# A change to a kernel

A Trainium2 kernel in raw Bass. Each change is traced through the code before it is run; then its result is given, and at the end why.

## The inputs

From the reference program:

~~~python
D_MODEL = 1024
BATCH = 1
SEQ = 512
DEPTH = 2
DEC_BATCH = 8
DEC_SEQ = 8
PAST_LEN = 4096
PAGE_SIZE = 128
H_RET = 4
DK_RET = D_MODEL // 8
DV_RET = D_MODEL // 4
D_RET_QK = H_RET * DK_RET
D_RET_V = H_RET * DV_RET
RET_CHUNK = 128
ROPE_BASE = 10000.0
D_LRU = D_MODEL
N_LRU_BLOCKS = 8
LRU_BLOCK = D_LRU // N_LRU_BLOCKS
CONV_W = 4
RG_C = 8.0
D_FF = 4 * D_MODEL
NORM_EPS = 1e-6
GN_EPS = 1e-5
D_IN = 2 * D_RET_QK + 2 * D_RET_V + 2 * D_LRU + 2 * D_MODEL
kernel_name = 'hybrid_retention_rglru_adaln_step'
_drawn_inputs = setup_inputs
def setup_inputs(seed: int = 0) -> dict:
    key = jax.random.key(seed)
    ks = jax.random.split(key, 32)
    f32 = jnp.float32
    def nrm(k, shape, scale):
        return jax.random.normal(k, shape, f32) * scale
    u = jax.random.uniform(ks[20], (DEPTH, D_LRU), f32, 0.9, 0.999)
    a0 = u ** (1.0 / RG_C)
    lru_lambda = jnp.log(a0) - jnp.log1p(-a0)
    return {
        'x_prompt': nrm(ks[0], (BATCH, SEQ, D_MODEL), 1.0),
        'x_sample': nrm(ks[1], (DEC_BATCH, DEC_SEQ, D_MODEL), 1.0),
        'c_prompt': nrm(ks[2], (BATCH, D_MODEL), 1.0),
        'c_sample': nrm(ks[3], (DEC_BATCH, D_MODEL), 1.0),
        'state_ret': nrm(ks[4], (DEPTH, DEC_BATCH, H_RET, DK_RET, DV_RET), 0.5),
        'state_lru': nrm(ks[5], (DEPTH, DEC_BATCH, D_LRU), 0.5),
        'state_conv': nrm(ks[6], (DEPTH, DEC_BATCH, CONV_W - 1, D_LRU), 1.0),
        'w_ada': nrm(ks[7], (DEPTH, D_MODEL, 6 * D_MODEL), 0.5 * D_MODEL ** -0.5),
        'b_ada': nrm(ks[8], (DEPTH, 6 * D_MODEL), 0.01),
        'norm1_g': 1.0 + nrm(ks[9], (DEPTH, D_MODEL), 0.02),
        'norm2_g': 1.0 + nrm(ks[10], (DEPTH, D_MODEL), 0.02),
        'w_in': nrm(ks[11], (DEPTH, D_MODEL, D_IN), D_MODEL ** -0.5),
        'w_proj_ret': nrm(ks[12], (DEPTH, D_RET_V, D_MODEL), D_RET_V ** -0.5),
        'w_proj_lru': nrm(ks[13], (DEPTH, D_LRU, D_MODEL), D_LRU ** -0.5),
        'w_out': nrm(ks[14], (DEPTH, D_MODEL, D_MODEL), D_MODEL ** -0.5),
        'conv_w': nrm(ks[15], (DEPTH, CONV_W, D_LRU), CONV_W ** -0.5),
        'conv_b': nrm(ks[16], (DEPTH, D_LRU), 0.01),
        'w_rg_a': nrm(ks[17], (DEPTH, N_LRU_BLOCKS, LRU_BLOCK, LRU_BLOCK), LRU_BLOCK ** -0.5),
        'b_rg_a': nrm(ks[18], (DEPTH, D_LRU), 0.01),
        'w_rg_x': nrm(ks[19], (DEPTH, N_LRU_BLOCKS, LRU_BLOCK, LRU_BLOCK), LRU_BLOCK ** -0.5),
        'b_rg_x': nrm(ks[21], (DEPTH, D_LRU), 0.01),
        'lru_lambda': lru_lambda,
        'w_mlp1': nrm(ks[22], (DEPTH, D_MODEL, D_FF), D_MODEL ** -0.5),
        'w_mlp2': nrm(ks[23], (DEPTH, D_FF, D_MODEL), D_FF ** -0.5),
        'final_g': 1.0 + nrm(ks[24], (D_MODEL,), 0.02),
    }
def setup_inputs(seed=0):
    import zlib
    import numpy as np
    out = dict(_drawn_inputs(seed))
    spreads = {}
    factors = {'norm2_g': 4.523, 'b_rg_a': 38.392, 'b_rg_x': 8.0, 'final_g': 8.224}
    for name, (base, spread) in spreads.items():
        noise = np.random.default_rng([zlib.crc32(name.encode()), seed]).standard_normal(out[name].shape)
        drawn = base * np.exp(spread * noise) if base else spread * noise
        out[name] = __import__('jax').numpy.asarray(drawn.astype(out[name].dtype))
    for name, factor in factors.items():
        out[name] = (out[name] * factor).astype(out[name].dtype)
    return out
~~~

## The kernel

This version passes the check below. Parts that the changes do not touch are left out, as marked.

~~~python
from contextlib import ExitStack
import numpy as np
import concourse.bass as bass
from concourse import mybir
F32 = mybir.dt.float32
F32R = mybir.dt.float32r
ALU = mybir.AluOpType
ACT = mybir.ActivationFunctionType
DM, SEQ, DEPTH, DB, DS, PAST = 1024, 512, 2, 8, 8, 4096
HEADS, DK, DV, CHUNK = 4, 128, 256, 128
GELU_CUBE = 0.044715
NORM_EPS, GN_EPS, DEC_W = 1e-6, 1e-5, 4
KT = DM // 128
COLS = 32
HALVES = 64
HALF_P, HALF_S = SEQ // 2, DB * DS // 2
HALF = HALF_P + HALF_S
TOK = 2 * HALF
GROUPS = 1 + DB
# ... lines 20 to 27 left out
NB_S = DB * DS
# ... lines 29 to 31 left out
AT_Q, AT_K, AT_V = 0, 4, 8
AT_MA, AT_G, AT_XL, AT_GL, _, AT_MB, AT_LRU, AT_OUT = (16 + 8 * n for n in range(8))
AT_MLP = AT_OUT + 8
QUARTERS = 4
LAYER_TILES = AT_MLP + QUARTERS * 16
# ... lines 37 to 39 left out
for _name, _w in (("ident", 128), ("mean", 128), ("strips", 96), ("pick", 128), ("cos", TOK), ("sin", TOK), ("qdec", HEADS * (CHUNK + DS)), ("mask", HEADS * CHUNK),
                  ("mask_s", HEADS * NB_S), ("kdm", HEADS * DB // 2), ("kdec", HEADS), ("cdec", HEADS),
# ... lines 42 to 47 left out
class Chain:
    def __init__(self, eng, sem, base):
        self.eng, self.sem, self.base, self.n = eng, sem, base, 0
    def link(self, ins, carry=None):
        self.n += 1
        ins.then_inc(self.sem, 1)
        self.eng.wait_ge(self.sem, self.base + self.n)
        if carry is not None:
# ... lines 56 to 63 stand in the diff
    return tile[:, :, HALF_P:HALF]
def build(nc, stream, ada_in, x_in, c_in, small_in, fg_in, h0_in, conv_in, wrg_in, state_in, const_in,
          y_out, ret_p_out, lru_out, conv_out, ret_s_out):
    ctx = ExitStack()
    with ctx:
        at = [(nc.sbuf_base + 31) // 32 * 32]
        def place(name, shape, dt=F32, offset=None):
            size = int(np.prod(shape[1:])) * 4
            if offset is None:
                offset = at[0]
                at[0] += (size + 31) // 32 * 32
                assert at[0] <= nc.sbuf_usable_end, (name, at[0])
            t = nc.alloc_sbuf_tensor_at(name, shape, dt, offset=offset)
            offs[name] = offset
            return t
        offs = {}
        raw = place("raw", [128, 4, 1024])
        weight_h = place("weight_h", [128, 2, 1024], F32R)
        weight_l = place("weight_l", [128, 2, 1024], F32R)
        x = place("x", [128, KT, TOK])
        h_hi = place("h_hi", [128, KT, TOK], F32R)
        h_lo = place("h_lo", [128, KT, TOK], F32R)
# ... lines 86 to 89 left out
        o_t = place("o_t", [128, KT, TOK], F32, offs["b_hi"])
        tmp = place("tmp", [128, 8, TOK])
        side = place("side", [128, 2, 672])
        v_tok = place("v_tok", [128, SEQ // 128, DM], F32, offs["tmp"])
        v_s = place("v_s", [128, DM], F32, offs["side"])
        lo = offs["b_lo"]
        ada_raw = [place(f"ada_raw{n}", [128, 1024], F32, offs["mix"] + n * 4096) for n in range(4)]
        ada_row = place("ada_row", [128, 512], F32, offs["mix"] + 4 * 4096)
        two_raw = [place(f"two_raw{n}", [128, 1024], F32, at_byte) for n, at_byte in
                   enumerate([offs["qk"] + 2 * TOK * 4 + q * 4096 for q in range(3)] + [offs["side"]])]
        first_raw = [ada_raw] + [[place(f"first_raw{g}_{q}", [128, 1024], F32, offs[home] + q * 4096) for q in range(4)]
                                 for g, home in ((1, "b_hi"), (2, "b_lo"), (3, "h_lo"))]
        x_part = place("x_part", [128, 2, NB_S], F32, offs["side"] + 4096)
        on_p = place("on_p", [128, 2, DV], F32, offs["tmp"] + 4 * 4096)
        p_m = place("p_m", [128, 2, CHUNK], F32, lo + 8192)
        kd_p = place("kd_p", [128, 2, DK], F32, lo + 9216)
        k_st = place("k_st", [128, 2, 2, CHUNK], F32, lo + 10240)
# ... lines 107 to 112 stand in the diff
        o_lo = place("o_lo", [128, KT, TOK], F32R, offs["tmp"])
        lru_t = place("lru_t", [128, 8, TOK], F32, lo)
        s_p = place("s_p", [128, 2, DV], F32, offs["taps"])
        kd_s = place("kd_s", [128, DB // 2, DK], F32, offs["taps"])
# ... lines 117 to 123 left out
        ada = place("ada", [128, 6 * KT, GROUPS])
# ... lines 125 to 148 left out
        ident, mean_w, strips, pick = cst("ident"), cst("mean"), cst("strips"), cst("pick")
        acc = [ctx.enter_context(nc.psum_tensor(f"acc{n}", [128, 2, 512], F32)) for n in range(2)]
        misc = ctx.enter_context(nc.psum_tensor("misc", [128, 4, 512], F32))
        def sem(name):
            return ctx.enter_context(nc.semaphore(name))
        raw_loaded = [sem(f"raw_loaded{n}") for n in range(4)]
        h_split, l_split, tile_done, acc_free = sem("h_split"), sem("l_split"), sem("tile_done"), sem("acc_free")
# ... lines 156 to 161 left out
        first_loaded = [ada_loaded] + [[sem(f"first_loaded{g}_{n}") for n in range(4)] for g in range(1, ADA_PROLOGUE)]
        two_loaded = [sem(f"two_loaded{n}") for n in range(4)]
        ada_used, ada_copied = sem("ada_used"), sem("ada_copied")
# ... lines 165 to 171 stand in the diff
        on_ready, on_turned, o_t_ready, ret_p_stored = sem("on_ready"), sem("on_turned"), sem("o_t_ready"), sem("ret_p_stored")
        state_loaded, state_stored = [sem(f"state_loaded{n}") for n in range(2)], [sem(f"state_stored{n}") for n in range(2)]
        s_stage_ready, s_scores_ready, s_masked_ready = sem("s_stage_ready"), sem("s_scores_ready"), sem("s_masked_ready")
        s_o_ready, s_update_ready, s_state_ready = sem("s_o_ready"), sem("s_update_ready"), sem("s_state_ready")
        s_mv_ready, s_gstd_ready, s_chain, s_on_ready = sem("s_mv_ready"), sem("s_gstd_ready"), sem("s_chain"), sem("s_on_ready")
        s_turned, s_o_t_ready = sem("s_turned"), sem("s_o_t_ready")
# ... lines 178 to 181 left out
        gates_ready, gates_read, r_ready, a_ready, e_ready, e_root = sem("gates_ready"), sem("gates_read"), sem("r_ready"), sem("a_ready"), sem("e_ready"), sem("e_root")
# ... lines 183 to 189 left out
        scaled, s_scaled, spread, spread_kept = sem("scaled"), sem("s_scaled"), sem("spread"), sem("spread_kept")
        c_cleared, strip_ready, hist_ready = sem("c_cleared"), sem("strip_ready"), sem("hist_ready")
        def carry(eng):
# ... lines 193 to 199 stand in the diff
        std, rstd = qk[:, 0, 0:HALF], qk[:, 0, HALF:TOK]
# ... lines 201 to 206 stand in the diff
            return rows[:, :, 1:GROUPS].rearrange("p k (a b) -> p k a b", a=2).unsqueeze(4).to_broadcast([128, KT, 2, DB // 2, DS])
        def column(tile, m):
            return tile[:, m:m + 1, 0:1].rearrange("p o a -> p (o a)")
# ... lines 210 to 215 left out
        def _(sp):
            def load(t, slot):
                sp.dma_start(raw[:, slot, :], stream[bass.ds(t, 1)].rearrange("o p n -> (o p) n")).then_inc(raw_loaded[slot], 16)
            def load_range(lay, first, count):
                with sp.Fori(0, count // 4) as i:
                    for j in range(4):
                        sp.wait_ge(l_split, lay * LAYER_TILES + i * 4 + (first + j + 1))
                        load(lay * LAYER_TILES + i * 4 + (first + j + 4), j)
            def load_ada(n, before):
                for j in range(4):
                    sp.wait_ge(ada_used, before * 4 + j + 1)
                    sp.dma_start(ada_raw[j][:], ada_in[n * 4 + j]).then_inc(ada_loaded[j], 16)
            def load_first(n):
                for j in range(4):
                    sp.dma_start(first_raw[n][j][:], ada_in[(n + 2) % ADA_PROLOGUE * 4 + j]).then_inc(first_loaded[n][j], 16)
            def load_two(n):
                for j in range(4):
# ... lines 233 to 238 stand in the diff
            for t in (2, 3):
                load(t, t)
            sp.dma_start(const[:, NFIRST:NCONST], const_in[:, NFIRST:NCONST]).then_inc(tables_loaded, 16)
            for lay in range(DEPTH):
                if lay == 0:
                    for t in range(AT_MA):
                        load_step(lay, t)
                        if t % 2 == 1 and t < 13:
# ... lines 247 to 253 stand in the diff
                load_ada(n, n - 1 - lay)
                load_two(n + 1)
                load_range(lay, AT_OUT + 4, 4)
                if lay == 0:
                    for qt in range(QUARTERS):
                        for t in range(16):
                            sp.wait_ge(l_split, qt * 16 + (AT_MLP + t + 1))
# ... lines 261 to 268 left out
            for m in range(0, KT, 2):
                sp.wait_ge(y_done if m < 6 else y_rest, m + 1 if m < 6 else m - 5)
                sp.dma_start(y_out[:, m, :], tmp[:, m, :]).then_inc(stored, 16)
        @block.scalar
        def _(act):
# ... lines 274 to 276 left out
            act.dma_start(tmp[:, 0, 0:KT * GROUPS], c_in).then_inc(c_loaded, 16)
# ... lines 278 to 280 left out
            for t in range(2):
                act.dma_start(raw[:, t, :], stream[t]).then_inc(raw_loaded[t], 16)
# ... lines 283 to 290 left out
            A(e_neg, tmp[:, 3, 0:16], ACT.Exp, scale=-1.0).then_inc(setup_act, 1)
            for dst, src in [(fg[:], fg_in), (lru_c[:], h0_in), (conv_c[:], conv_in)]:
                act.dma_start(dst, src).then_inc(params_loaded, 16)
            for t in range(2):
                act.dma_start(wrg[:, t, :], wrg_in[t]).then_inc(wrg_loaded[t], 16)
            def split_h(lay, off, i, j):
                act.wait_ge(tile_done, lay * LAYER_TILES + i * 4 + (off + j + 1))
                act.wait_ge(raw_loaded[(j + 2) % 4], lay * (LAYER_TILES * 4) + i * 16 + 16 * (off // 4 + (j + 2) // 4 + 1))
                A(weight_h[:, j % 2, :], raw[:, (j + 2) % 4, :], ACT.Copy).then_inc(h_split, 1)
            def copied(lay, off, i, j):
                act.wait_ge(acc_free, lay * LAYER_TILES + i * 4 + (off + j + 3))
# ... lines 302 to 305 left out
            def ada_row_out(p):
                act.wait_ge(ada_used, p * 8 + 8)
                A(ada_row[:], misc[:, 2 + p % 2, :], ACT.Copy).then_inc(ada_copied, 1)
            def ada_sum_out(p):
# ... lines 310 to 312 left out
                A(ada_sum[:].rearrange("p (g q) c -> p g q c", g=2), pair[:, :, :, 0:GROUPS], ACT.Copy).then_inc(ada_out_ready, 1)
# ... lines 314 to 316 left out
            def norm_std(n):
                act.wait_ge(mean_ready, n + 1)
                A(std, misc[:, 0, 0:HALF], ACT.Sqrt, bias=eps_n[:]).then_inc(std_ready, 1)
            def scale_tile(m, scale):
                A(prompt(one(tmp, m)), prompt(one(x, m)), ACT.Identity, scale=column(scale, m)).then_inc(scaled, 1)
            def load_root_table():
                A(gstd[:, 0:1], eps_n[:], ACT.Sqrt)
            def high(n, shift_at):
                for m in range(KT):
                    act.wait_ge(xn_ready, n * 9 + (m + 2 if n and m else m + 1))
# ... lines 327 to 333 stand in the diff
                norm_std(n)
                ada_row_out(pair)
                ada_sum_out(pair)
                high(n, shift_at)
            for lay in range(DEPTH):
# ... lines 339 to 361 left out
                        elif t % 4 == 1:
                            ada_sum_out(p)
                for t in range(AT_V):
# ... lines 365 to 375 stand in the diff
                    A(dst, misc[:, 3, :].rearrange("p (c d) -> p c d", c=4), ACT.Copy).then_inc(o_t_ready, 1)
                def store_state(i):
                    act.wait_ge(s_ready, lay * 8 + (i * 4 + 4) + 1)
                    act.dma_start(ret_p_out[bass.ds(lay * 4 + i * 2, 2)].rearrange("h p n -> p h n"), s_p[:]).then_inc(ret_p_stored, 16)
                def load_state(i, e):
                    act.wait_ge(state_stored[e], lay * 32 + i * 16 + 1)
# ... lines 382 to 384 left out
                for t in range(8):
                    i, c = t // 4, t % 4
                    n = lay * 8 + t
                    if t == 4:
                        split_h(lay, AT_MA, zero, t)
# ... lines 390 to 394 left out
                    A(one(mix, zero + t), one(mix, zero + t), ACT.Sigmoid).then_inc(ma_ready, 1)
# ... lines 396 to 401 left out
                def round_gated(m):
                    act.wait_ge(g_gated, lay * 8 + m + 1)
                    A(one(b_hi, m), one(tmp, m), ACT.Copy).then_inc(g_rounded, 1)
                for i in range(2):
                    for j in range(4):
# ... lines 407 to 415 left out
                        A(one(tmp, zero + m), acc[j % 2][:, :, 0:HALF], ACT.Sigmoid).then_inc(g_sig, 1)
# ... lines 417 to 422 left out
                        else:
# ... lines 424 to 427 left out
                            last.then_inc(s_o_t_ready, 1)
                            act.wait_ge(s_state_ready, n * 4 + 4)
                            act.dma_start(ret_s_out[bass.ds(lay, 1), :, bass.ds(i * 2 + e, 1)].rearrange("l b h p n -> p (l b h) n"), s_s[:, e]).then_inc(state_stored[e], 16)
                for m in range(KT):
                    n, a, strip = lay * 8 + m, acc[m % 2][:, :, 0:HALF], side[:, m % 2, 0:STRIP]
                    act.wait_ge(tile_done, lay * LAYER_TILES + (AT_XL + m + 1))
                    act.wait_ge(conv_kept, lay * 8 + max(m - 1, 0) + 1)
                    act.wait_ge(acc_free, lay * LAYER_TILES + (AT_XL + m + 2))
                    A(halves(strip[:, PAD:PAD + SEQ]), prompt(a), ACT.Copy)
                    fresh = strip[:, PAD + SEQ:STRIP].rearrange("p (a b t) -> p a b t", a=2, t=PAD + DS)[:, :, :, PAD:PAD + DS]
                    A(fresh, sample(a).rearrange("p a (b t) -> p a b t", t=DS), ACT.Copy).then_inc(acc_free, 1)
                    split_h(lay, AT_XL, 0, m)
                    act.wait_ge(acc_free, lay * LAYER_TILES + (AT_XL + m + 3))
# ... lines 441 to 446 left out
                def gate_tanh(m):
# ... lines 448 to 452 left out
                    A(halves(t1), misc[:, 2:4, 0:HALF], ACT.Tanh, bias=half_bx[:, lm:lm + 1], scale=0.5).then_inc(gates_read, 1)
# ... lines 454 to 465 left out
                def gelu_square(m):
# ... lines 467 to 470 left out
                    act.wait_ge(acc_free, lay * LAYER_TILES + (AT_GL + 2 * m + 2))
                    A(halves(side[:, m % 2, 0:TOK]), a, ACT.Square)
                    A(halves(g), a, ACT.Copy).then_inc(acc_free, 1)
                def gelu_root(m):
                    act.wait_ge(cube_ready, lay * 8 + m + 1)
                    A(side[:, m % 2, 0:TOK], side[:, m % 2, 0:TOK], ACT.Tanh, scale=0.7978845608028654 * GELU_CUBE).then_inc(gelu_tanh, 1)
                for e in range(2):
                    act.wait_ge(state_stored[e], lay * 32 + 32 + 1)
# ... lines 479 to 488 left out
                with act.Fori(0, 2) as i:
                    for j in range(4):
# ... lines 491 to 493 left out
                        A(one(tmp, m), acc[j % 2][:, :, 0:HALF], ACT.Sigmoid).then_inc(mb_sig, 1)
                        A(one(b_hi, m), one(qk, m), ACT.Copy).then_inc(y_rounded, 1)
# ... lines 496 to 499 left out
                act.wait_ge(tile_done, lay * LAYER_TILES + (AT_LRU + 8))
                for m in range(KT):
                    act.wait_ge(m_ready, lay * 8 + m + 1)
                    A(one(b_hi, zero + m), one(mix, zero + m), ACT.Copy).then_inc(m_rounded, 1)
# ... lines 504 to 519 left out
                for qt in range(QUARTERS):
                    for m in range(8):
# ... lines 522 to 524 left out
                        A(one(b_hi, m), tmp[:, 2 + m % 2, :].rearrange("p (a b) -> p a b", a=2), ACT.Copy).then_inc(u_rounded, 1)
                    if qt == QUARTERS - 1 and lay == 0:
                        act.wait_ge(scales_ready, 2 * lay + 3)
                    for m in range(8):
                        split_h(lay, AT_MLP + 8, qt * 4, m)
                        ada_in_mlp(qt, 8 + m)
                        if qt == QUARTERS - 1 and m:
# ... lines 532 to 534 left out
                            else:
                                A(tmp[:, m - 1, :], x[:, m - 1, :], ACT.Identity, scale=fg[:, m - 1:m]).then_inc(scaled, 1)
# ... lines 537 to 540 left out
            A(tmp[:, KT - 1, :], x[:, KT - 1, :], ACT.Identity, scale=fg[:, KT - 1:KT]).then_inc(scaled, 1)
            norm_std(2 * DEPTH)
            act.wait_ge(spread, 2 * DEPTH + 1)
            A(qk[:, 1, :].rearrange("p (a b) -> p a b", a=2), misc[:, 0:2, 0:HALF], ACT.Copy).then_inc(spread_kept, 1)
# ... lines 545 to 548 left out
            for m in range(1, KT, 2):
                act.wait_ge(y_done if m < 6 else y_rest, m + 1 if m < 6 else m - 5)
                act.dma_start(y_out[:, m, :], tmp[:, m, :]).then_inc(stored, 16)
# ... lines 552 to 557 left out
        def _(dve):
            V = nc.vector
            dve.sem_inc(acc_free, 2)
# ... lines 561 to 593 left out
            def first_split(t):
                dve.wait_ge(raw_loaded[t], 16)
                V.tensor_copy(weight_h[:, t, :], raw[:, t, :]).then_inc(h_split, 1)
                dve.wait_ge(h_split, t + 1)
                V.tensor_tensor(weight_l[:, t, :], raw[:, t, :], weight_h[:, t, :].bitcast(F32), ALU.subtract).then_inc(l_split, 1)
            def split_l(lay, off, i, j):
                dve.wait_ge(h_split, lay * LAYER_TILES + i * 4 + (off + j + 3))
                V.tensor_tensor(weight_l[:, j % 2, :], raw[:, (j + 2) % 4, :], weight_h[:, j % 2, :].bitcast(F32), ALU.subtract).then_inc(l_split, 1)
            def done(lay, off, i, j):
                dve.wait_ge(tile_done, lay * LAYER_TILES + i * 4 + (off + j + 1))
            def copied(lay, off, i, j):
                dve.wait_ge(acc_free, lay * LAYER_TILES + i * 4 + (off + j + 3))
            def root(n):
                dve.wait_ge(std_ready, n + 1)
# ... lines 608 to 618 stand in the diff
                                           ALU.add, ALU.subtract).then_inc(h_ready, 1)
            def norm(n, scale, shift_at):
                scale_samples(n, x, scale)
                if n == 0:
# ... lines 623 to 626 left out
                V.tensor_tensor(samples(tmp), samples(tmp), spread_s.unsqueeze(1).to_broadcast([128, KT, 2, HALF_S]), ALU.mult).then_inc(s_scaled, 1)
                for m in range(KT):
                    dve.wait_ge(scaled, n * KT + m + 1)
                    V.tensor_tensor(prompt(one(tmp, m)), prompt(one(tmp, m)), spread_p, ALU.mult).then_inc(xn_ready, 1)
# ... lines 631 to 637 stand in the diff
                carry(dve)
                def gains(lay, scale, seg, g_at):
                    gb = small[:, bass.ds(lay, 1), g_at:g_at + KT].rearrange("p o k -> p (o k)").unsqueeze(2).to_broadcast([128, KT, GROUPS])
                    V.scalar_tensor_tensor(scale[:], ada[:, seg * KT:(seg + 1) * KT, :], 1.0, gb, ALU.add, ALU.mult).then_inc(scales_ready, 1)
# ... lines 642 to 651 left out
                for off, factor in ((AT_Q, 1.0), (AT_K, DK ** -0.5)):
                    for j in range(4):
                        split_l(lay, off, 0, j)
                        done(lay, off, 0, j)
                        a = acc[j % 2][:, :, 0:HALF]
                        c0 = 4 * (j % 2)
                        t1, t2 = (o_t[:, c0 + q, :].rearrange("p (a b) -> p a b", a=2) for q in range(2))
                        dve.wait_ge(qk_ready, lay * 8 + max(off - AT_Q + j - 1, 0) + 1)
                        V.scalar_tensor_tensor(t1, a, factor, cos, ALU.mult, ALU.mult)
                        V.scalar_tensor_tensor(t2[0:64], a[64:128], factor, sin[64:128], ALU.mult, ALU.mult)
# ... lines 662 to 674 stand in the diff
                        dve.wait_ge(scores_ready, n + 1)
                        for e in range(2):
                            h = i * 2 + e
                            V.tensor_tensor(p_m[:, e, :], misc[:, 0, e * 256:e * 256 + 128], mask[:, bass.ds(h, 1), :].rearrange("p o t -> p (o t)"), ALU.mult)
                            last = V.tensor_scalar(kd_p[:, e, :], misc[:, 0, e * 256 + 128:e * 256 + 256], kdec[:, bass.ds(h, 1)], None, ALU.mult)
                        last.then_inc(masked_ready, 1)
                        done(lay, AT_MA, i, c)
                        V.tensor_copy(one(mix, i * 4 + c), acc[c % 2][:, :, 0:HALF]).then_inc(acc_free, 1)
                        split_l(lay, AT_MA, i, c)
                        dve.wait_ge(o_ready, n + 1 + 1)
                        if c == 0:
                            dve.wait_ge(ret_p_stored, lay * 32 + i * 16 + 1)
# ... lines 687 to 700 left out
                def split_gated(m):
                    dve.wait_ge(g_rounded, lay * 8 + m + 1)
                    V.tensor_tensor(one(o_lo, m), one(tmp, m), one(b_hi, m).bitcast(F32), ALU.subtract).then_inc(o_split, 1)
                for i in range(2):
                    for j in range(4):
# ... lines 706 to 709 left out
                        if j % 2 == 0:
# ... lines 711 to 715 left out
                            dve.wait_ge(ret_p_stored, lay * 32 + 32 + 1)
                            km = kdm[:, bass.ds(h, 1), :].rearrange("p o b -> p (o b)").unsqueeze(2).to_broadcast([NB_S, DB // 2, DK])
                            V.tensor_tensor(kd_s[0:NB_S], kt, km, ALU.mult).then_inc(s_masked_ready, 1)
                        split_l(lay, AT_G, i, j)
                        dve.wait_ge(g_sig, lay * 8 + i * 4 + (j + 1))
                        V.tensor_tensor(one(tmp, m), acc[j % 2][:, :, 0:HALF], one(tmp, m), ALU.mult).then_inc(acc_free, 1)
# ... lines 722 to 727 left out
                        for half in range(2):
                            pair = 2 * half + j % 2
                            s = s_s[:, e, 2 * pair:2 * pair + 2, :].rearrange("p b n -> p (b n)")
                            V.scalar_tensor_tensor(s, s, cdec_s[:, bass.ds(h, 1)], misc[:, 2 + half, :], ALU.mult, ALU.add).then_inc(s_state_ready, 1)
# ... lines 732 to 734 left out
                        if j % 2 == 0:
                            dve.wait_ge(s_gstd_ready, n + 1)
                            ch.link(V.reciprocal(grs[:, 0:1], gstd[:, 0:1]))
                            V.tensor_scalar(on_s[:], o, mv[:, 0, 0:1], grs[:, 0:1], ALU.subtract, ALU.mult).then_inc(s_on_ready, 1)
                for m in range(KT):
# ... lines 740 to 760 left out
                    V.tensor_copy(kept, rows_s[:, :, DS:DS + PAD]).then_inc(conv_kept, 1)
                    if m < 2:
                        split_gated(6 + m)
                def gated_input(m):
                    n = lay * 8 + m
                    _, t0, t1, _, _ = lru_rows(m)
                    dve.wait_ge(gates_read, n + 1 + 1)
                    V.tensor_scalar(t0, t0, 0.5, 0.5, ALU.mult, ALU.add).then_inc(r_ready, 1)
                    V.scalar_tensor_tensor(halves(t1), halves(t1), 1.0, one(qk, m), ALU.add, ALU.mult)
                def root_argument(m):
# ... lines 771 to 774 left out
                    V.scalar_tensor_tensor(t0, t0, 1.0, t2, ALU.add, ALU.mult).then_inc(e_ready, 1)
                def scans(m):
# ... lines 777 to 783 left out
                    first = lambda b: sample(b).rearrange("p a (b t) -> p a b t", t=DS)[:, :, :, 0]
# ... lines 785 to 794 left out
                    V.tensor_copy(lru_c[:, n, 1:GROUPS].rearrange("p (a b) -> p a b", a=2),
                                  sample(h).rearrange("p a (b t) -> p a b t", t=DS)[:, :, :, DS - 1]).then_inc(scans_done, 1)
                def gelu_inner(m):
                    dve.wait_ge(acc_free, lay * LAYER_TILES + (AT_GL + 2 * m + 3))
                    V.scalar_tensor_tensor(side[:, m % 2, 0:TOK], side[:, m % 2, 0:TOK], 1.0 / GELU_CUBE, lru_rows(m)[0], ALU.add, ALU.mult).then_inc(cube_ready, 1)
                def gelu(m):
                    dve.wait_ge(gelu_tanh, lay * 8 + (m + 1))
                    g = lru_rows(m)[0]
                    V.scalar_tensor_tensor(g, side[:, m % 2, 0:TOK], 1.0, g, ALU.add, ALU.mult).then_inc(gelu_ready, 1)
                def gated_scan(m):
                    dve.wait_ge(scans_done, lay * 8 + m + 2)
                    dve.wait_ge(gelu_ready, lay * 8 + m + 2)
                    V.scalar_tensor_tensor(one(qk, m), halves(lru_rows(m)[0]), 0.5, one(qk, m), ALU.mult, ALU.mult).then_inc(y_ready, 1)
                zero = lay * 0
                gated_input(0)
                for m in range(KT):
# ... lines 811 to 815 left out
                    V.tensor_tensor(one(mix, m), acc[1][:, :, 0:HALF], one(mix, m), ALU.mult).then_inc(acc_free, 1)
# ... lines 817 to 822 left out
                with dve.Fori(0, 2) as i:
                    for j in range(4):
# ... lines 825 to 828 left out
                        V.tensor_tensor(one(b_lo, m), one(qk, m), one(b_hi, m).bitcast(F32), ALU.subtract).then_inc(acc_free, 1)
                def merge(i, j):
                    m = i * 4 + j
                    done(lay, AT_LRU, i, j)
                    V.tensor_tensor(one(tmp, m), acc[j % 2][:, :, 0:HALF], one(tmp, m), ALU.mult).then_inc(acc_free, 1)
# ... lines 834 to 896 left out
        def _(pool):
# ... lines 898 to 919 left out
            for lay in range(DEPTH):
# ... lines 921 to 928 left out
                for i in range(2):
                    for c in range(4):
# ... lines 931 to 933 left out
                        cols = slice((c // 2) * HALF + (c % 2) * CHUNK, (c // 2) * HALF + (c % 2) * CHUNK + CHUNK)
# ... lines 935 to 940 left out
                def stage_samples(h):
# ... lines 942 to 944 left out
                    dst = q_sm[:].rearrange("p (a b s) -> p a b s", a=2, s=COLS)[:, :, :, 0:DS]
                    src = sample(one(qk, h)).rearrange("p a (b t) -> p a b t", t=DS)
# ... lines 947 to 950 left out
                def gate_head(h):
                    pool.wait_ge(s_o_t_ready, lay * 4 + h + 1 + 1)
                    for m in (2 * h, 2 * h + 1):
                        pool.wait_ge(acc_free, lay * LAYER_TILES + (AT_G + m + 3))
                        G.tensor_tensor(one(tmp, m), one(tmp, m), one(o_t, m), ALU.mult).then_inc(g_gated, 1)
# ... lines 956 to 960 left out
                pool.wait_ge(acc_free, lay * LAYER_TILES + (AT_LRU + 2))
# ... lines 962 to 964 left out
                for qt in range(QUARTERS):
# ... lines 966 to 968 left out
                    for j in range(8):
                        pool.wait_ge(acc_free, lay * LAYER_TILES + qt * 16 + (AT_MLP + j + 3))
                        G.tensor_tensor(tmp[:, 2 + j % 2, :], tmp[:, j % 2, :], tmp[:, j % 2, :], ALU.mult).then_inc(u_ready, 1)
# ... lines 972 to 979 left out
            for m in range(6, KT):
                G.tensor_tensor(tmp[:, m, :], tmp[:, m, :], qk[:, 1, :], ALU.mult).then_inc(y_rest, 1)
        @block.tensor
        def _(pe):
            M = nc.tensor.matmul
            for one_more in start_at_1["pe"]:
                pe.sem_inc(one_more, 1)
            def stream_tile(lay, off, i, j, rhs_hi, rhs_lo, ready=None):
                pe.wait_ge(l_split, lay * LAYER_TILES + i * 4 + (off + j + 1))
                pe.wait_ge(acc_free, lay * LAYER_TILES + i * 4 + (off + j + 1))
                for k in range(KT):
                    if ready is not None:
                        ready(k)
                    wh = weight_h[:, j % 2, k * 128:(k + 1) * 128]
                    wl = weight_l[:, j % 2, k * 128:(k + 1) * 128]
                    for n, (w, r) in enumerate(((wh, rhs_hi), (wh, rhs_lo), (wl, rhs_hi))):
                        for half in range(2):
                            last = M(acc[j % 2][:, half, 0:HALF], w, r[:, k, half * HALF:(half + 1) * HALF], start=(k == 0 and n == 0), stop=(k == KT - 1 and n == 2))
                last.then_inc(tile_done, 1)
# ... lines 999 to 1004 left out
            def mean_square(n):
                pe.wait_ge(squares_ready, n + 1)
                for h in range(2):
                    rows, cols = strips_of(h)
                    M(misc[rows, 0, 0:HALF], mean_w[:, 0:HALVES], qk[:, 0, cols], start=True, stop=False)
                pe.wait_ge(act_squares, KT // 2 + n)
                for h in range(2):
                    rows, cols = strips_of(h)
# ... lines 1013 to 1020 left out
            def first_mean():
                pe.wait_ge(squares_ready, 1)
                pe.wait_ge(act_squares, KT // 2)
                for m in range(KT):
                    for h in range(2):
                        rows, cols = strips_of(h)
                        last = M(misc[rows, 0, 0:HALF], mean_w[:, 0:HALVES], qk[:, m, cols], start=(m == 0), stop=(m == KT - 1))
                last.then_inc(mean_ready, 1)
            def first_pair(lay, off, n):
                pe.wait_ge(l_split, lay * LAYER_TILES + off + 2)
                pe.wait_ge(acc_free, lay * LAYER_TILES + off + 2)
                for j in range(2):
                    for k in range(KT):
                        if j == 0:
                            pe.wait_ge(h_rounded, n * 9 + k + 2)
# ... lines 1036 to 1038 left out
                for j in range(2):
                    for k in range(KT):
                        if j == 0:
                            pe.wait_ge(h_ready, n * 9 + k + 2)
                        for half in range(2):
                            last = M(acc[j][:, half, 0:HALF], weight_h[:, j, k * 128:(k + 1) * 128], h_lo[:, k, half * HALF:(half + 1) * HALF], start=False, stop=(k == KT - 1))
                    last.then_inc(tile_done, 1)
            pe.wait_ge(setup_dve, 1)
            for lay in range(DEPTH):
                def ada_group(n, loads, slots=ada_raw, loaded=ada_loaded):
# ... lines 1049 to 1051 left out
                    for j in range(4):
                        pe.wait_ge(loaded[j], loads * 16 + 16)
                        for kk in range(2):
                            k = 2 * j + kk
                            cols = slice(COLS * (k % 4), COLS * (k % 4 + 1))
# ... lines 1057 to 1086 left out
                            ada_group(n, n + ADA_SHIFT)
                        elif t % 4 == 1:
                            turn(n // 2)
                first_pair(lay, AT_Q, 2 * lay)
# ... lines 1091 to 1111 stand in the diff
                    for e in range(2):
                        for half in range(2):
                            last = nc.tensor.transpose(misc[:, 3, (2 * e + half) * 128:(2 * e + half + 1) * 128], on_p[:, e, half * 128:(half + 1) * 128], ident)
                    last.then_inc(on_turned, 1)
                for i in range(2):
                    for c in range(4):
                        n = lay * 8 + (i * 4 + c)
                        pe.wait_ge(stage_ready, n + 1)
                        for e in range(2):
                            qc = qk[:, bass.ds(lay * 0 + (i * 2 + e), 1), (c // 2) * HALF + (c % 2) * CHUNK:(c // 2) * HALF + (c % 2) * CHUNK + CHUNK].rearrange("p o t -> p (o t)")
# ... lines 1122 to 1136 stand in the diff
                            M(misc[:, 1, e * 256:e * 256 + 256], p_m[:, e, :], v, start=True, stop=(c == 0))
                            if c:
                                M(misc[:, 1, e * 256:e * 256 + 256], q_st[:, c % 2, e, :], s_p[:, e, :], start=False, stop=True)
                            last = M(misc[:, 2, e * 256:e * 256 + 256], kd_p[:, e, :], v, start=True, stop=True)
                        last.then_inc(o_ready, 1)
                def sample_scores(n, h):
                    pe.wait_ge(s_stage_ready, n + 1)
                    M(misc[0:NB_S, 0, 0:NB_S], k_ss[:], sample(one(qk, h)), start=True, stop=True)
                    nc.tensor.transpose(misc[0:NB_S, 0, 128:256], k_ss[:], ident).then_inc(s_scores_ready, 1)
                def sample_o(n, v):
                    pe.wait_ge(s_masked_ready, n + 1)
                    pe.wait_ge(s_o_t_ready, n + 1)
                    carry(pe)
# ... lines 1150 to 1162 left out
                for i in range(2):
                    for j in range(4):
# ... lines 1165 to 1172 left out
                        if j % 2 == 0:
                            pe.wait_ge(state_loaded[e], lay * 32 + i * 16 + 16)
                            sample_o(n, v_s[0:NB_S, v_cols])
                            pe.wait_ge(o_t_ready, lay * 8 + 8 + 1)
# ... lines 1177 to 1188 left out
                def gates(m):
# ... lines 1190 to 1192 left out
                    pe.wait_ge(gates_read, n + 1)
# ... lines 1194 to 1198 left out
                pe.wait_ge(s_o_t_ready, lay * 4 + 4 + 1)
# ... lines 1200 to 1224 left out
def constants():
# ... lines 1226 to 1230 left out
    half = DK // 2
# ... lines 1232 to 1245 left out
    tok = np.arange(NB_S)
    diff = tok[None, :] - tok[:, None]
    same = (tok[None, :] // DS == tok[:, None] // DS) & (diff >= 0)
    put("mask_s", np.where(same[:, None], np.exp(np.maximum(diff, 0)[:, None] * log_g[None, :, None]), 0.0))
    own = tok[:, None] // DS % (DB // 2) == np.arange(DB // 2)[None, :]
    put("kdm", own[:, None, :] * np.exp((DS - 1.0 - tok % DS)[:, None, None] * log_g[None, :, None]))
    put("kdec", np.exp((CHUNK - 1.0 - idx)[:, None] * log_g[None]))
    put("cdec", np.broadcast_to(np.exp(CHUNK * log_g), (128, HEADS)))
    put("cdec_s", np.broadcast_to(np.exp(DS * log_g), (128, HEADS)))
    put("ident", np.eye(128))
    put("mean", np.full((128, 128), 1.0 / DM))
    put("pick", np.broadcast_to(np.arange(128)[:, None] % HALVES == 0, (128, 128)))
    put("strips", (np.arange(128)[:, None] % COLS == np.arange(96)[None, :]) & (np.arange(96)[None, :] % PAIR < GROUPS))
# ... lines 1259 to 1264 stand in the diff
    a = np.moveaxis(a, -1, 0)
    return np.ascontiguousarray(np.moveaxis(a.reshape((KT, 128) + a.shape[1:]), 0, 1))
def behind_prompt(a):
    return np.ascontiguousarray(np.concatenate([np.zeros_like(a[:, :, :1]), a], axis=2))
def kernel(**inputs):
    import concourse.bacc as bacc
    from concourse.bass_utils import run_bass_kernel_spmd as run
    a = {k: np.asarray(v) for k, v in inputs.items()}
    w = []
# ... lines 1274 to 1280 stand in the diff
            w += [w1[q * 8:(q + 1) * 8], tiles(w2[q * 1024:(q + 1) * 1024])]
    w.append(w[0][:STREAM - DEPTH * LAYER_TILES])
    w_ada = np.concatenate([ada_tiles(a["w_ada"][l]) for l in range(DEPTH)])
    stream = np.concatenate(w)
    xp = per_feature(a["x_prompt"][0]).reshape(128, KT, 2, HALF_P)
    xs = per_feature(a["x_sample"].reshape(NB_S, DM)).reshape(128, KT, 2, HALF_S)
    small = np.concatenate([
        a["b_ada"].reshape(DEPTH, 48, 128), a["norm1_g"].reshape(DEPTH, KT, 128), a["norm2_g"].reshape(DEPTH, KT, 128),
        a["conv_w"].reshape(DEPTH, DEC_W * KT, 128)] + [a[n].reshape(DEPTH, KT, 128) for n in ("conv_b", "b_rg_a", "b_rg_x", "lru_lambda")], axis=1)
    w_rg = np.concatenate([a["w_rg_a"], a["w_rg_x"]], axis=3).reshape(DEPTH * KT, 128, 256)
    arrays = {
        "stream": stream,
        "ada_in": w_ada,
        "x_in": np.ascontiguousarray(np.concatenate([xp, xs], axis=3).reshape(128, KT, TOK)),
# ... lines 1295 to 1319 left out
~~~

## The check

Each version is built for the chip and then run in the instruction-level simulator with its race detector on. The run must end, and the outputs must be finite and agree with the reference within bounds. A version can fail by a data race, a semaphore race, a deadlock, NaN or inf, wrong values, a read of memory that it has not written, or a refusal by the build. The simulator fills memory that was never written with NaN and refuses most reads of bytes that still belong to an earlier tile.

## Change 1, to the kernel above

~~~diff
--- before.py
+++ after.py
@@ -56,8 +56,6 @@
             carry(self.eng)
 def one(buf, m):
     return buf[:, bass.ds(m, 1), :].rearrange("p o (a b) -> p (o a) b", a=2)
-def v_bank(j):
-    return 2 if j >= 6 else 0
 def prompt(tile):
     return tile[:, :, 0:HALF_P]
 def sample(tile):
@@ -107,6 +105,7 @@
         q_st = place("q_st", [128, 2, 2, CHUNK], F32, lo + 12288)
         s_s = place("s_s", [128, 2, DB, DV], F32, lo)
         k_ss = place("k_ss", [128, NB_S], F32, lo + 16640)
+        h_s = place("h_s", [128, KT, NB_S], F32, lo + 16384)
         on_s = place("on_s", [128, DV], F32, lo + 16896)
         wrg = place("wrg", [128, 2, 256])
         taps = place("taps", [128, STRIP])
@@ -165,7 +164,7 @@
         ada_turned, ada_out_ready, ada_ready, scales_ready = sem("ada_turned"), sem("ada_out_ready"), sem("ada_ready"), sem("scales_ready")
         squares_ready, square_chain, mean_ready, std_ready = sem("squares_ready"), sem("square_chain"), sem("mean_ready"), sem("std_ready")
         rstd_ready, xn_ready, h_rounded, h_ready = sem("rstd_ready"), sem("xn_ready"), sem("h_rounded"), sem("h_ready")
-        qk_ready, v_turned, v_ready = sem("qk_ready"), sem("v_turned"), sem("v_ready")
+        qk_ready, v_done, v_odd, v_ready = sem("qk_ready"), sem("v_done"), sem("v_odd"), sem("v_ready")
         ma_ready = sem("ma_ready")
         stage_ready, scores_ready, masked_ready = sem("stage_ready"), sem("scores_ready"), sem("masked_ready")
         o_ready, s_ready, mv_ready, gstd_ready, norm_chain = sem("o_ready"), sem("s_ready"), sem("mv_ready"), sem("gstd_ready"), sem("norm_chain")
@@ -193,7 +192,7 @@
             eng.sem_inc(waited, 1)
         start_at_1 = {
             "dve": (x_mlp, x_mixed, qk_ready, conv_kept, lru_u_ready, scans_done, y_ready, gelu_ready, s_ready),
-            "act": (v_ready, o_t_ready, s_o_t_ready, gates_read, state_stored[0], state_stored[1], ret_p_stored),
+            "act": (o_t_ready, s_o_t_ready, gates_read, state_stored[0], state_stored[1], ret_p_stored),
             "pe": (o_ready, s_o_ready),
             "pool": (o_split,),
         }
@@ -201,6 +200,8 @@
         spread_p, spread_s = misc[:, 0:2, 0:HALF_P], misc[:, 0:2, HALF_P:HALF]
         def samples(tile):
             return tile[:].rearrange("p k (a c) -> p k a c", a=2)[:, :, :, HALF_P:HALF]
+        def tmp_s(n):
+            return samples(tmp) if n % 2 else h_s[:].rearrange("p k (a c) -> p k a c", a=2)
         def by_sample(tile):
             return samples(tile).rearrange("p k a (b t) -> p k a b t", t=DS)
         def to_samples(rows):
@@ -233,6 +234,8 @@
                     sp.dma_start(two_raw[j][:], ada_in[n * 4 + j]).then_inc(two_loaded[j], 16)
             def load_step(lay, t):
                 sp.wait_ge(l_split, lay * LAYER_TILES + (t + 1))
+                if t >= AT_V:
+                    sp.wait_ge(tile_done, lay * LAYER_TILES + (t + 1))
                 load(lay * LAYER_TILES + (t + 4), t % 4)
             for n in range(ADA_PROLOGUE):
                 load_first(n)
@@ -247,7 +250,9 @@
                             n = ADA_PROLOGUE + t // 2
                             load_ada(n, n - 1)
                 else:
-                    load_range(lay, 0, AT_MA)
+                    load_range(lay, 0, AT_V)
+                    for t in range(AT_V, AT_MA):
+                        load_step(lay, t)
                 load_range(lay, AT_MA, AT_OUT + 4 - AT_MA)
                 n = lay * ADA_GROUPS + ADA_JOINT
                 sp.wait_ge(m_split, lay * KT + KT)
@@ -327,7 +332,7 @@
                     A(prompt(one(h_hi, m)), prompt(one(tmp, m)), ACT.Identity, bias=column(ada, m + shift_at)).then_inc(h_rounded, 1)
                     if m == 0:
                         act.wait_ge(xn_ready, n * 9 + (2 if n else 9))
-                        A(samples(h_hi), samples(tmp), ACT.Copy).then_inc(h_rounded, 1)
+                        A(samples(h_hi), tmp_s(n), ACT.Copy).then_inc(h_rounded, 1)
             def joint(n, pair, scale, shift_at):
                 square_last(n)
                 scale_tile(KT - 1, scale)
@@ -365,11 +370,12 @@
                     split_h(lay, AT_Q, 0, t)
                     ada_between(t)
                 for j in range(8):
+                    if j % 4 == 3:
+                        for c in range(4):
+                            act.wait_ge(v_done, lay * 8 + j - 3 + c + 1)
+                            A(v_tok[:, c, j // 4 * 512:j // 4 * 512 + 512], acc[c // 2][:, c % 2, :], ACT.Copy).then_inc(acc_free, 1)
                     split_h(lay, AT_V, 0, j)
                     ada_between(AT_V + j)
-                    act.wait_ge(v_turned, lay * 8 + j + 1)
-                    A(v_tok[:, :, j * 128:(j + 1) * 128], misc[:, v_bank(j), :].rearrange("p (c d) -> p c d", c=4), ACT.Copy)
-                    A(v_s[0:NB_S, j * 128:(j + 1) * 128], misc[0:NB_S, v_bank(j) + 1, 0:128], ACT.Copy).then_inc(v_ready, 1)
                 def o_evac(i, c, n):
                     act.wait_ge(on_turned, n + 1)
                     dst = o_t[:, bass.ds(i * 4, 4), (c // 2) * HALF + (c % 2) * CHUNK:(c // 2) * HALF + (c % 2) * CHUNK + CHUNK]
@@ -608,11 +614,12 @@
                 V.reciprocal(rstd, std).then_inc(rstd_ready, 1)
             def scale_samples(n, source, scale):
                 V.tensor_tensor(by_sample(tmp), by_sample(source), to_samples(scale), ALU.mult).then_inc(s_scaled, 1)
-            def shift_samples(shift_at):
-                V.tensor_tensor(by_sample(tmp), by_sample(tmp), to_samples(ada[:, shift_at:shift_at + KT, :]), ALU.add).then_inc(xn_ready, 1)
+            def shift_samples(n, shift_at):
+                dst = tmp_s(n).rearrange("p k a (b t) -> p k a b t", t=DS)
+                V.tensor_tensor(dst, by_sample(tmp), to_samples(ada[:, shift_at:shift_at + KT, :]), ALU.add).then_inc(xn_ready, 1)
             def low(n, shift_at):
                 dve.wait_ge(h_rounded, n * 9 + 2)
-                V.tensor_tensor(samples(h_lo), samples(tmp), samples(h_hi).bitcast(F32), ALU.subtract).then_inc(h_ready, 1)
+                V.tensor_tensor(samples(h_lo), tmp_s(n), samples(h_hi).bitcast(F32), ALU.subtract).then_inc(h_ready, 1)
                 for m in range(KT):
                     dve.wait_ge(h_rounded, n * 9 + (m + 2 if m else 1))
                     V.scalar_tensor_tensor(prompt(one(h_lo, m)), prompt(one(tmp, m)), column(ada, m + shift_at), prompt(one(h_hi, m)).bitcast(F32),
@@ -631,7 +638,7 @@
                     if m == (0 if n else KT - 1):
                         dve.wait_ge(s_scaled, 2 * n + 2)
                         dve.wait_ge(ada_ready, (2 if n == 0 else lay * ADA_PAIRS + 4) + 2)
-                        shift_samples(shift_at)
+                        shift_samples(n, shift_at)
                 low(n, shift_at)
             for lay in range(DEPTH):
                 dve.wait_ge(x_mlp, lay * 32 + 1)
@@ -662,13 +669,15 @@
                         V.scalar_tensor_tensor(t2[64:128], a[0:64], factor, sin[0:64], ALU.mult, ALU.mult).then_inc(acc_free, 1)
                         copied(lay, off, 0, j)
                         V.tensor_tensor(qk[:, off - AT_Q + j, :], o_t[:, c0, :], o_t[:, c0 + 1, :], ALU.add).then_inc(qk_ready, 1)
-                with dve.Fori(0, 2) as i:
-                    for j in range(4):
-                        done(lay, AT_V, i, j)
-                        dst = o_t[:, 2 + j % 2, :]
-                        V.tensor_copy(dst[:, 0:SEQ].rearrange("p (a b) -> p a b", a=2), prompt(acc[j % 2]))
-                        V.tensor_copy(dst[:, SEQ:TOK].rearrange("p (a b) -> p a b", a=2), sample(acc[j % 2])).then_inc(acc_free, 1)
-                        split_l(lay, AT_V, i, j)
+                for j in range(8):
+                    if j % 4 == 3:
+                        half = j // 4
+                        v_half = v_s[0:NB_S, half * 512:half * 512 + 512]
+                        done(lay, AT_V, 0, j)
+                        V.tensor_copy(v_half, misc[NB_S:2 * NB_S, half, :]).then_inc(v_odd, 1)
+                        dve.wait_ge(v_odd, lay * 2 + half + 1)
+                        V.tensor_tensor(v_half, misc[0:NB_S, half, :], v_half, ALU.add).then_inc(v_ready, 1)
+                    split_l(lay, AT_V, 0, j)
                 for i in range(2):
                     for c in range(4):
                         n = lay * 8 + i * 4 + c
@@ -1091,21 +1100,36 @@
                 for t in range(2, AT_V):
                     stream_tile(lay, AT_Q, 0, t, h_hi, h_lo)
                     ada_between(t)
-                def turn_v(n, j):
-                    pe.wait_ge(acc_free, n[0] + (j + 3))
-                    pe.wait_ge(v_ready, n[1] + j + 1)
-                    src = o_t[:, 2 + j % 2, :]
-                    bank = v_bank(j)
-                    for c in range(4):
-                        nc.tensor.transpose(misc[:, bank, c * 128:(c + 1) * 128], src[:, c * 128:(c + 1) * 128], ident)
-                    nc.tensor.transpose(misc[0:NB_S, bank + 1, 0:128], src[:, SEQ:TOK], ident).then_inc(v_turned, 1)
-                n = (lay * LAYER_TILES + AT_V, lay * 8)
+                def v_chunk(j, c):
+                    first, last_k = j % 4 == 0, j % 4 == 3
+                    cols = slice((c // 2) * HALF + (c % 2) * CHUNK, (c // 2) * HALF + (c % 2) * CHUNK + CHUNK)
+                    if first:
+                        pe.wait_ge(acc_free, lay * LAYER_TILES + AT_V + (c // 2 + 1 if j == 0 else c + 3))
+                    for kk in range(2):
+                        k = 2 * (j % 4) + kk
+                        wh, wl = (w[:, j % 2, kk * 512:(kk + 1) * 512] for w in (weight_h, weight_l))
+                        t_hi, t_lo = (one(t, k).rearrange("p a b -> p (a b)")[:, cols] for t in (h_hi, h_lo))
+                        for n, (t, w) in enumerate(((t_hi, wh), (t_hi, wl), (t_lo, wh))):
+                            last = M(acc[c // 2][:, c % 2, :], t, w, start=(first and kk == 0 and n == 0), stop=(last_k and kk == 1 and n == 2))
+                    if last_k:
+                        last.then_inc(v_done, 1)
+                def v_samples(j):
+                    for kk in range(2):
+                        k = 2 * (j % 4) + kk
+                        last = M(misc[NB_S * kk:NB_S * (kk + 1), j // 4, :], h_s[:, k, :], raw[:, j % 4, kk * 512:(kk + 1) * 512], start=(j % 4 == 0), stop=(j % 4 == 3))
+                    return last
                 for j in range(8):
-                    stream_tile(lay, AT_V, 0, j, h_hi, h_lo)
-                    if j:
-                        turn_v(n, j - 1)
+                    pe.wait_ge(l_split, lay * LAYER_TILES + (AT_V + j + 1))
+                    for c in range(2):
+                        v_chunk(j, c)
+                    if j % 4 != 3:
+                        last = v_samples(j)
+                    for c in range(2, 4):
+                        v_chunk(j, c)
+                    if j % 4 == 3:
+                        last = v_samples(j)
+                    last.then_inc(tile_done, 1)
                     ada_between(AT_V + j)
-                v_base = n
                 def turn_o(n):
                     pe.wait_ge(on_ready, n + 1)
                     pe.wait_ge(o_t_ready, n + 1)
@@ -1122,15 +1146,13 @@
                             M(misc[:, 0, e * 256:e * 256 + 128], k_st[:, c % 2, e, :], qc, start=True, stop=True)
                             last = nc.tensor.transpose(misc[:, 0, e * 256 + 128:e * 256 + 256], k_st[:, c % 2, e, :], ident)
                         last.then_inc(scores_ready, 1)
-                        if n == lay * 8:
-                            turn_v(v_base, 7)
                         stream_tile(lay, AT_MA, lay * 0, 4 * i + c, h_hi, h_lo)
                         if i or c:
                             turn_o(lay * 8 + (i * 4 + c - 1))
                         pe.wait_ge(masked_ready, n + 1)
                         if n == lay * 8:
-                            pe.wait_ge(v_ready, lay * 8 + 8 + 1)
-                            carry(pe)
+                            pe.wait_ge(acc_free, lay * LAYER_TILES + AT_MA + 2)
+                            pe.wait_ge(v_ready, lay * 2 + 2)
                         pe.wait_ge(s_ready, n + 1)
                         for e in range(2):
                             v = v_tok[:, c, bass.ds(lay * 0 + (i * 512 + e * 256), 256)]
@@ -1259,6 +1281,8 @@
     return t
 def tiles(w):
     return w.reshape(KT, 128, -1, 128).transpose(2, 1, 0, 3).reshape(-1, 128, 1024)
+def token_major(w):
+    return w.reshape(4, 2, 128, 2, 512).transpose(3, 0, 2, 1, 4).reshape(-1, 128, 1024)
 def ada_tiles(w):
     return w.reshape(4, 2, 128, ADA_GROUPS, 512).transpose(3, 0, 2, 1, 4).reshape(-1, 128, 1024)
 def per_feature(a):
@@ -1274,7 +1298,7 @@
     for l in range(DEPTH):
         z = a["w_in"][l]
         cut = lambda lo, hi: tiles(z[:, lo:hi])
-        w += [cut(0, 2048), cut(5120, 6144), cut(2048, 3072), cut(3072, 4096), np.stack([cut(4096, 5120), tiles(a["w_proj_ret"][l])], axis=1).reshape(-1, 128, 1024),
+        w += [cut(0, 1024), token_major(z[:, 1024:2048]), cut(5120, 6144), cut(2048, 3072), cut(3072, 4096), np.stack([cut(4096, 5120), tiles(a["w_proj_ret"][l])], axis=1).reshape(-1, 128, 1024),
               cut(6144, 7168), tiles(a["w_proj_lru"][l]), tiles(a["w_out"][l])]
         w1, w2 = tiles(a["w_mlp1"][l]), a["w_mlp2"][l]
         for q in range(QUARTERS):
~~~

### Trace

1. The diff, hunk by hunk.
- `v_bank` goes.
- `h_s` is placed at `lo + 16384`, [128, 8, 64] F32.
- `v_turned` becomes `v_done` and `v_odd`, and `v_ready` loses its start at 1.
- `tmp_s(n)` picks `h_s` for even n and tmp samples for odd n.
- SP: `load_step` adds a `tile_done` wait for t >= AT_V. Layer 1 uses `load_range(lay, 0, AT_V)`, then steps.
- ACT: `high` copies from `tmp_s(n)`. The V loop evacuates `acc` into `v_tok` at j%4==3.
- DVE: `shift_samples` and `low` use `tmp_s(n)`. The V loop adds two halves of misc bank 0 or 1 into `v_s`.
- PE: `turn_v` and the V `stream_tile` give way to `v_chunk` and `v_samples`. The wait before the first o matmul becomes `acc_free` and `v_ready`.
- Host: `token_major` reorders the V weights.

2. `h_s` space. It takes 8*64*4 = 2048 bytes, lo+16384 to lo+18432. `lru_t` at the same base has 8*576*4 = 18432 bytes, so the end is the same. `s_s` has 16384 bytes and stops where `h_s` begins; `first_raw[2]` likewise ends at lo+16384. `k_ss` and `on_s` lie inside it. `on_s` is written by DVE after its chunk loop, which waits on `o_ready` from PE, behind all V matmuls. `k_ss` is staged by the pool in left-out lines, so its ordering cannot be read here.

3. Is `h_s` written before PE reads it? DVE `shift_samples(n, ...)` writes it for n = 0 and 2 and raises `xn_ready`. ACT copies it and raises `h_rounded`, and `first_pair` waits `h_rounded` up to n*9+9. V comes later in PE order. The view has token order (a b t), the order that `v_s` had. Closed.

4. Host layout. `token_major` yields tile (column half, pair of k), with row p and columns kk*512. Tile j covers half j//4 and k = 2*(j%4)+kk, which matches `k = 2 * (j % 4) + kk`. Eight tiles, the same count as before.

5. Raw lifetime. `v_samples` reads `raw[:, j % 4, :]`; stream tile 8+j sits in slot j%4. SP overwrites that slot at `load(t+4)` after `tile_done` >= t+1 with t = 8+j. The increment sits on or after the sample matmul, so raw is protected. `load_range(lay, 0, 8)` runs 2 trips and the steps cover t = 8..15; the counts agree.

6. PSUM legality. The sample output is 64 partitions by 512 fp32, one bank, at partitions 0 or 64. Per the Trainium skill's PSUM page, a starting matmul clears bits in the bank only over the quadrants it writes. kk=0 and kk=1 use different quadrants, so neither start clears the other. `v_chunk` has one bank per c (`acc[c // 2][:, c % 2, :]`) with start only at j%4==0, kk=0, n=0. Accumulation is sound.

7. `acc_free` counts. It starts at 2 and gets 8 from Q and K, so 10 = AT_V+2. j=0 waits 9 for c=0,1 and 10 for c=2,3. ACT adds four at j=3; j=4 waits 11, 12, 13, 14 for c=0..3. After j=7 it is 18 = AT_MA+2. Could DVE's first MA increment stand in for ACT's last V increment? DVE runs `split_l(lay, AT_V, 0, 7)` before MA, which waits for the `h_split` that ACT raises after its evacuation. Ordered.

8. `v_s`. DVE copies misc[64:128] down, waits its own `v_odd` at 1 then 2 in layer 0, and adds misc[0:64]: one PSUM input and one SBUF input, which is legal. `v_ready` reaches 2 per layer, and PE waits `lay * 2 + 2`. `done(lay, AT_V, 0, 3)` needs tile_done 12 in layer 0, where the increment follows the samples. Good.

9. Where is `tile_done` attached in V? For j%4 != 3 the order is: `v_chunk(j, 0)`, `v_chunk(j, 1)`, `last = v_samples(j)`, `v_chunk(j, 2)`, `v_chunk(j, 3)`, `last.then_inc(tile_done, 1)`. `v_chunk` has its own local `last` and returns nothing. So the outer `last` is still the sample matmul, and the increment fires on its completion, before chunks 2 and 3 (12 matmuls of 512 columns) have run. For j = 3 and 7, `last = v_samples(j)` follows chunk 3 and the increment is at the end.

10. Does anyone use that increment to free what chunks 2 and 3 read? ACT `split_h(lay, AT_V, 0, 0)` waits `tile_done` >= 9 in layer 0, then `raw_loaded[2]`, and writes `weight_h[:, 0, :]` from raw slot 2 (tile 10). Chunks 2 and 3 of j=0 read `weight_h[:, 0, kk*512:...]` through `wh`, as the moving operand. DVE then waits `h_split` and writes `weight_l[:, 0, :]`, which the same chunks read through `wl`.

11. Can another wait hold ACT back? For j=0 nothing printed stands between; `v_done` is waited on only at j%4==3. Tile 10's load was issued after l_split 7, so it does not wait for V's chunks. PE's chunk 2 waits only `acc_free` 10, which orders nothing against ACT's write. In-order matmuls guarantee that chunks 0 and 1 finished at the increment, not the later ones. The write and the reads are unordered.

12. Middle and last trips. j=1, 2, 4, 5 and 6 have the same placement, with slots 1, 0, 0, 1 and 0. j=3 and j=7 are safe because their increment is on the last matmul. Layer 1 repeats the pattern.

13. `v_tok` writes. ACT's copy at j=3 reads one bank of `acc` after `v_done` for that chunk while PE works in other banks. Tmp's normalized data was last read in `low`, whose `h_ready` PE awaited before the Q tiles. Clean.

14. Weighing. Space, counts and PSUM use hold on the printed lines. The early `tile_done` leaves ACT's write of `weight_h`, and DVE's of `weight_l`, unordered with PE's reads in chunks 2 and 3, from the first V tile of layer 0. A missing order exists on every schedule, so the race detector should report it before wrong values of `v_tok` reach an output. The forecast is a data race.

Verdict before the run: it fails with a data race (chance of passing: 4 in 100).

### Result

The version failed with a data race.

~~~text
RaceCondition: Single-core race (core 0)
READ(weight_h_50) without proper synchronization with prior op WRITE(weight_h_50) which is Activation instruction #52, but this READ is only synchronized with Activation instructions through #51.
Prior Instruction I-815 : ACT Activation wait:S[raw_loaded2]>=48 out=[dt.float32r@weight_h_50_set:[[2048, 128], [1, 1024]]] in=[dt.float32@raw_49_set+2048:[[4096, 128], [1, 1024]], 0, 1, 0] func=ActivationFunctionType.Copy  update:S[h_split]++1
Current Instruction I-8580 :  PE Matmult wait:S[acc_free]>=10 out=[dt.float32@acc1_set:[[1024, 128], [1, 512]]] in=[dt.float32r@weight_h_50_set:[[2048, 128], [1, 512]], dt.float32r@h_hi_53_set+288:[[4608, 128], [1, 128]]] start_tensor_calc=True stop_tensor_calc=False tile_size=(128, 128) tile_position=(0, 0) 
~~~

## Trying a fix

Steps 9 to 11 found this. The message's ACT I-815, waiting `raw_loaded2`>=48, is the `weight_h` write; PE I-8580, waiting `acc_free`>=10 and writing `acc1`, opens chunk 2 of j=0. `tile_done` must sit on each tile's last matmul, whatever its kind.

~~~diff
--- before.py
+++ after.py
@@ -1114,4 +1114,5 @@
                     if last_k:
                         last.then_inc(v_done, 1)
+                    return last
                 def v_samples(j):
                     for kk in range(2):
@@ -1126,5 +1127,5 @@
                         last = v_samples(j)
                     for c in range(2, 4):
-                        v_chunk(j, c)
+                        last = v_chunk(j, c)
                     if j % 4 == 3:
                         last = v_samples(j)
~~~

For j%4 != 3 `tile_done` now fires on chunk 3's last matmul, behind every read of the weights and of `raw`; for j%4 == 3 it stays on the sample matmul. Counts, banks and space are unchanged, and no new wait can deadlock. The remaining risk is a fault the early race hid, such as the pool's left-out staging of `k_ss` over `h_s`. A pass is likely. Chance of passing: 84 in 100.

The patched version passed the check.

The run confirms that the message's race is gone and that the check finds no second fault; the patched version was not run on a chip. The patch cures the fault by moving one increment, and the samples stay between chunks 1 and 2. The weight slots are no longer released early. SP's reload of `raw`, which `load_step` holds on the same `tile_done`, now also waits for chunks 2 and 3, although they do not read `raw`. For `j % 4 == 3` the new assignment is overwritten by `last = v_samples(j)`.

## Why change 1 failed

The rule that decides the case is that the increment which frees a buffer must follow the last read of it. It comes from this code; the Trainium skill's overview says that engines run in parallel unless semaphores order them, and its TensorE page that matmuls complete in program order. Before the change `stream_tile` protected these weights by incrementing on its final matmul. A chip would be harmed too: ACT can replace weights that PE is still streaming.

The trace in hindsight. The trace's forecast was right; steps 9 to 11 decided it and hold. Step 13 is false in "`h_ready` PE awaited before the Q tiles": `first_pair` awaits it inside Q tiles 0 and 1, after their high-part matmuls; its conclusion stands, since V comes later. Step 2 left `k_ss` against `h_s` open on left-out lines; the patched version passed with that placement, so the simulator found nothing there. The `weight_l` half of step 10 is not named by the message; the same early increment released it, and the same repair covers it.

To carry over. When matmuls of a tile are reordered or split into helpers, check which instruction the releasing increment is attached to, and that no matmul behind that instruction on the queue still reads the contents it releases.
